# A change to a kernel

A Trainium2 kernel in raw Bass. Each change is traced through the code before it is run; then its result is given, and at the end why.

## The inputs

From the reference program:

~~~python
D_MODEL = 1024
BATCH = 1
SEQ = 128
DEPTH = 1
DEC_BATCH = 1
DEC_SEQ = 2048
PAST_LEN = 128
GRID_W = 64
D_MIX = D_MODEL
D_RNN = D_MIX // 2
D_HY = D_MIX - D_RNN
N_RNN_HEADS = 8
RNN_HEAD_DIM = D_RNN // N_RNN_HEADS
RG_CONV_W = 4
RG_C = 8.0
HY_CONV_W = 3
HY_ORDER = 2
HY_BANDS = 16
HY_EMB = 1 + 2 * HY_BANDS
HY_FH = 64
HY_DECAY_TARGET = 1e-2
HY_DECAY_PCT_SHORT = 0.3
HY_DECAY_PCT_LONG = 1.5
D_FF = ((8 * D_MODEL // 3 + 127) // 128) * 128
FFN_CONV_W = 3
D_IN = 2 * D_RNN + 3 * D_HY
N_MOD = 6
EPS = 1e-6
kernel_name = 'hymba_rglru_hyena_prefix_dit_step'
~~~

The reference program's inputs, by name, type and shape:

~~~text
x_prompt: float32 [1, 128, 1024]
x_sample: float32 [1, 2048, 1024]
state_rglru: float32 [1, 1, 2, 512]
c: float32 [1, 1024]
c_ctx: float32 [1024]
w_ada: float32 [1, 1024, 6144]
b_ada: float32 [1, 6144]
g_norm1: float32 [1, 1024]
g_norm2: float32 [1, 1024]
w_in: float32 [1, 1024, 2560]
rg_conv_w: float32 [1, 4, 512]
rg_conv_b: float32 [1, 512]
rg_gate_w: float32 [1, 2, 2, 8, 64, 64]
rg_gate_b: float32 [1, 2, 2, 512]
rg_a: float32 [1, 2, 512]
hy_conv_w: float32 [1, 3, 1536]
hy_conv_b: float32 [1, 1536]
hf_w1: float32 [1, 33, 64]
hf_b1: float32 [1, 64]
hf_w2: float32 [1, 64, 64]
hf_b2: float32 [1, 64]
hf_w3: float32 [1, 64, 2048]
hf_freq: float32 [1, 2, 64]
hy_bias: float32 [1, 2, 512]
g_rnn_out: float32 [1, 512]
g_hy_out: float32 [1, 512]
w_out: float32 [1, 1024, 1024]
w_up: float32 [1, 1024, 5632]
ffn_conv_w: float32 [1, 3, 3, 2816]
ffn_conv_b: float32 [1, 2816]
w_down: float32 [1, 2816, 1024]
g_final: float32 [1024]
~~~

## The kernel

This version passes the check below. Parts that the changes do not touch are left out, as marked.

~~~python
import math
from contextlib import ExitStack
import numpy as np
import concourse.bass as bass
from concourse import mybir
from concourse.alu_op_type import AluOpType as ALU
F32 = mybir.dt.float32
F32R = mybir.dt.float32r
ACT = mybir.ActivationFunctionType
P = 128
D_MODEL = 1024
KM = D_MODEL // P
# ... lines 13 to 17 left out
CT = D_RNN // P
# ... lines 19 to 21 left out
HY_EMB = 1 + 2 * HY_BANDS
# ... lines 23 to 30 left out
CTX_AT = SEQ_LAT
POS_LAT, POS_CTX = 2 * SEQ_LAT, 2 * SEQ_CTX
POS = POS_LAT + POS_CTX
POS_BLOCKS = [(s, min(512, POS - s)) for s in range(0, POS, 512)]
ROW_TILES = POS // P
# ... lines 36 to 42 left out
LAT, CTX = 0, 1
FILLED = {"mlp": 3, "constants": 5, "padded": 6, "gate_w": 7, "hyena": 9, "grid": 11}
ADA_EARLY = 2 * D_MODEL
LATE_W = 256
LATE_CHUNKS = (N_MOD * D_MODEL - ADA_EARLY) // LATE_W
LATE_PER_TILE = LATE_CHUNKS // CT
PAD_AT_LAT, PAD_AT_CTX = 2, 2 + SEQ_LAT + 3
PAD_LEN = PAD_AT_CTX + SEQ_CTX + 1
class Steps:
    def __init__(self, engine, sem, start=0):
        self.engine, self.sem, self.start, self.n = engine, sem, start, 0
# ... lines 54 to 68 left out
def norm_buffers(sb, norm_sems, tag, groups, sum_bank, rstd_banks, lent, lent_fold):
# ... lines 70 to 76 left out
    return {
# ... lines 78 to 84 left out
        "rstd": [bank.rearrange("p (g t) -> p g t", g=2) for bank in rstd_banks],
# ... lines 86 to 98 left out
def norm_scalar(nc, act, nb, shift, xh):
# ... lines 100 to 110 left out
    def high(b, k):
# ... lines 112 to 116 left out
        if shift is None:
            hi = nc.scalar.activation(xh[:, k, s:s + w], scaled, ACT.Copy)
# ... lines 119 to 134 left out
def norm_vector(nc, dve, nb, scale, shift, xh, xl):
# ... lines 136 to 155 left out
    def low(b, k):
# ... lines 157 to 161 left out
        if shift is None:
# ... lines 163 to 176 left out
def norm_gpsimd(nc, pool, nb, b):
# ... lines 178 to 180 left out
    for level in range(levels):
# ... lines 182 to 184 left out
        elif b:
            norm_wait(pool, nb, "summed", b)
        for g in range(groups):
            source, at, to = nb["fold"] if level else nb["square"], g * KM // groups, g * KM // groups // 2
            if level:
                at = to
            last = nc.gpsimd.tensor_tensor(nb["fold"][:, to:to + half, :w], source[:, at:at + half, :w],
                                           source[:, at + half:at + 2 * half, :w], ALU.add)
        norm_inc(last, nb, "folded")
def norm_tensor(pe, nb, ones, ident, first_product):
    groups = nb["groups"]
    def sums(b):
# ... lines 197 to 199 left out
        for g in range(groups):
            for tile in range(NORM_BLOCKS[b][1] // P):
                mm = pe.matmul(nb["sums"][:, 2 * g + tile:2 * g + tile + 1],
                               nb["fold"][:, g * KM // groups // 2, tile * P:tile * P + P], ones[:, 0:1],
                               start=True, stop=True)
        norm_inc(mm, nb, "summed")
    def spread(b):
# ... lines 207 to 209 left out
        for g in range(groups):
            for tile in range(NORM_BLOCKS[b][1] // P):
                at = 2 * g + tile
                mm = pe.matmul(nb["rstd"][b % 2][:, g, tile * P:tile * P + P],
                               nb["columns"][:, at:at + 1].broadcast_to([P, P]), ident[:], start=True, stop=True)
        norm_inc(mm, nb, "rstd_ready")
# ... lines 216 to 250 left out
def norm_and_weight_splits(nc, pool, nb, wb, units, zeroed=None, zero_ready=None):
# ... lines 252 to 255 left out
    if zeroed is not None:
# ... lines 257 to 268 left out
def modulation(nc, sem, d, keep):
# ... lines 270 to 276 left out
    with ExitStack() as ctx:
        def sb(name, shape, dt=F32):
            return ctx.enter_context(nc.sbuf_tensor(name, shape, dt))
# ... lines 280 to 285 left out
        hidden = sb("hidden", [P, POS])
# ... lines 287 to 289 left out
        ps = ctx.enter_context(nc.psum_tensor("mod_psum", [2, 2, 512], F32))
        turned = ctx.enter_context(nc.psum_tensor("mod_turned", [P, ADA_EARLY // P, 2], F32))
        ps_mlp = ctx.enter_context(nc.psum_tensor("mlp_psum", [P, 4, 512], F32))
# ... lines 293 to 307 left out
        with nc.Block() as block:
            @block.sync
            def _(sp):
# ... lines 311 to 324 left out
                sp.dma_start(d["hidden"], hidden[0:HY_FH]).then_inc(hidden_stored, 16)
                sp.wait_ge(hidden_stored, 16)
            @block.scalar
            def _(act):
# ... lines 329 to 342 left out
                def sine(n):
# ... lines 344 to 346 left out
                    out = feats if layer == 0 else hidden
# ... lines 348 to 354 left out
            def _(dve):
# ... lines 356 to 400 left out
                for n in range(len(flat) + 2):
# ... lines 402 to 405 left out
                    if done < chunks and n == chunk_after[done] + 3:
                        dve.wait_ge(chunk_done, done + 1)
                        at = done * width
                        nc.vector.tensor_tensor(rows[:, at:at + width], ps[:, done % 2, :], bias[:, at:at + width],
# ... lines 410 to 431 left out
            def _(pe):
# ... lines 433 to 443 left out
                for n, (layer, b) in enumerate(flat):
# ... lines 445 to 447 left out
                    if layer == 1:
                        pe.wait_ge(sine_done, flat.index((0, b)) + 1)
# ... lines 450 to 460 left out
def in_proj(nc, sem, d, keep):
    with ExitStack() as ctx:
        def sb(name, shape, dt=F32):
            return ctx.enter_context(nc.sbuf_tensor(name, shape, dt))
        def psum(name, shape, dt=F32):
            return ctx.enter_context(nc.psum_tensor(name, shape, dt))
# ... lines 467 to 479 left out
        with nc.Block() as block:
# ... lines 481 to 499 left out
            def _(act):
                norm_scalar(nc, act, nb, shift, xh)
                act.wait_ge(filled, FILLED["padded"])
                with act.Fori(0, N_CONV) as n:
                    for b, (s, w) in enumerate(TOKEN_BLOCKS):
                        act.wait_ge(wb["block_done"], n * NB + b + 1)
                        for at, width, m in segments(s, w):
                            to = at + (PAD_AT_LAT if m == LAT else PAD_AT_CTX - CTX_AT)
                            last = nc.scalar.activation(padded[:, to:to + width], banks[:, b, at - s:at - s + width],
                                                        ACT.Copy)
# ... lines 510 to 520 left out
            def _(dve):
# ... lines 522 to 524 left out
                with dve.Fori(0, N_CONV) as n:
# ... lines 526 to 528 left out
                    for tap in range(4):
                        weight = params[:, bass.ds(n * 4 + (cw0 + tap), 1)]
                        for to, at, width in ((0, 0, SEQ_LAT), (CTX_AT, PAD_AT_CTX - PAD_AT_LAT, SEQ_CTX)):
                            x, y = padded[:, at + tap:at + tap + width], result[:, to:to + width]
# ... lines 533 to 564 left out
def rglru(nc, sem, d, keep):
    RG_BANKS = 5
    with ExitStack() as ctx:
        def sb(name, shape, dt=F32):
            return ctx.enter_context(nc.sbuf_tensor(name, shape, dt))
# ... lines 570 to 575 left out
        banks = ctx.enter_context(nc.psum_tensor("rg_banks", [P, RG_BANKS, 512], F32))
        ada_sums = ctx.enter_context(nc.psum_tensor("late_sums", [2, 2, 512], F32))
        turned = ctx.enter_context(nc.psum_tensor("late_turned", [P, 256, 2], F32))
# ... lines 579 to 590 left out
        with nc.Block() as block:
# ... lines 592 to 655 left out
            def _(act):
# ... lines 657 to 668 left out
                def ada(c):
                    if c < LATE_CHUNKS:
                        act.wait_ge(ada_done, c + 1)
                        nc.scalar.activation(ada_rows[:, c % 2], ada_sums[:, c % 2, :LATE_W], ACT.Copy).then_inc(ada_row, 1)
                    if c:
                        act.wait_ge(ada_turned, c)
                        at = (ADA_EARLY + (c - 1) * LATE_W) // P
                        nc.scalar.activation(keep["mod"][:, at:at + LATE_W // P, :], turned[:, :LATE_W // P],
                                             ACT.Copy).then_inc(ada_out, 1)
                def decays(ct):
# ... lines 679 to 681 left out
                    for direction in range(2):
                        at = direction * CT + ct
                        n = 2 * ct + direction
                        gate = r[:, ct % 2, direction]
                        nc.scalar.activation(a[:, ct % 2, direction], gate, ACT.Exp,
                                             scale=keep["nsp8"][:, at:at + 1]).then_inc(decay_done, 1)
                        act.wait_ge(decay_done, 2 * n + 1)
                        nc.scalar.activation(gate, gate, ACT.Tanh, scale=keep["sp8"][:, at:at + 1]).then_inc(decay_done, 1)
# ... lines 690 to 744 left out
                        nc.vector.tensor_copy(states[:, ct, direction:direction + 1],
                                              s2[:, ct % 2, direction, end:end + 1]).then_inc(state_done, 1)
                    dve.wait_ge(state_done, 2 * ct + 2)
                    dve.wait_ge(y_loaded[ct % 2], ct // 2 * 16 + 16)
                    result = s2[:, ct % 2, 0]
                    nc.vector.tensor_tensor(result, result, s2[:, ct % 2, 1], ALU.add).then_inc(summed, 1)
                    dve.wait_ge(summed, ct + 1)
                    nc.vector.tensor_tensor(result, result, gy[:, ct % 2], ALU.mult).then_inc(out_ready, 1)
                for ct in range(CT):
                    one_less_squares(ct)
                    scans(ct)
                    if ct == CT - 1:
                        dve.wait_ge(ada_out, LATE_CHUNKS)
                        g0 = PARAMS["g2"][0]
                        gain = params[:, g0:g0 + KM].unsqueeze(2).broadcast_to([P, KM, 2])
                        nc.vector.scalar_tensor_tensor(out=keep["scale2"][:], in0=keep["mod"][:, SCALE2:SCALE2 + KM, :],
                                                       scalar=1.0, in1=gain, op0=ALU.add, op1=ALU.mult)
def interleave(*lists):
    keyed = [((i + 0.5) / len(x), n, i) for n, x in enumerate(lists) for i in range(len(x))]
    return [lists[n][i] for _, n, i in sorted(keyed)]
CONV_FORWARD = ([("turn_rows", j) for j in range(4)] + [("first", j) for j in range(8)]
                + [("turn_back", j) for j in range(8)] + [("second", j) for j in range(8)])
CONV_BACK = ([("back1", j) for j in range(8)] + [("turn_pairs", j) for j in range(8)]
             + [("back2", j) for j in range(4)])
def one_ahead(producer, consumer):
    return [(producer, 0)] + [x for j in range(8) for x in ((producer, j + 1), (consumer, j)) if x[1] < 8]
FILTER_FIRST, FILTER_SECOND = one_ahead("taps", "f_first"), one_ahead("f_turn_back", "f_second")
CTX_FORWARD = [("ctx_turn", 0), ("ctx_forward", 0)]
CTX_BACK = [("ctx_back", 0)]
CTX_TAPS, CTX_FILTER = [("ctx_taps", 0)], [("ctx_filter", 0)]
BATCHES = {"turn_rows": 4, "first": 8, "turn_back": 8, "second": 8, "back1": 8, "turn_pairs": 8, "back2": 4,
           "taps": 8, "f_first": 8, "f_turn_back": 8, "f_second": 8,
           "ctx_turn": 1, "ctx_forward": 1, "ctx_back": 1, "ctx_taps": 1, "ctx_filter": 1}
ONLY_FILTER = FILTER_FIRST[:8] + CTX_TAPS + FILTER_FIRST[8:] + FILTER_SECOND + CTX_FILTER
ONLY_CONV = interleave(CONV_FORWARD, CTX_FORWARD) + interleave(CONV_BACK, CTX_BACK)
def merge(pattern, conv, filter_, ctx):
    conv_left, filter_left = iter(conv), iter(filter_)
    merged = [next(conv_left if x == "c" else filter_left) for x in pattern]
    assert len(merged) == len(conv) + len(filter_)
    return interleave(merged, ctx)
BOTH = (merge("ccfcccffccfccfccfcfccfccfccfcfccfccfccfcfccf", CONV_FORWARD, FILTER_FIRST,
# ... lines 786 to 791 stand in the diff
            return ctx.enter_context(nc.sbuf_tensor(name, shape, dt))
        hidden = sb("hy_hidden", [P, POS])
        first_t, second_t = sb("first_table", [P, 256]), sb("second_table", [P, 32, P])
        f_first_t = sb("filter_first_table", [P, P])
        back1_t, back2_t = sb("back1_table", [P, 32, P]), sb("back2_table", [P, 64])
        ctx_fwd, ctx_inv = sb("ctx_forward_table", [P, 2, 2, P]), sb("ctx_back_table", [P, 2, P])
        decay = sb("decay", [P, ROW_TILES, P])
        w3 = sb("mlp_w3", [P, 2, P])
        v = sb("hy_v", [P, T])
        z = sb("hy_z", [P, T])
        gates = sb("hy_gates", [P, T])
        rows = sb("hy_rows", [P, 16, P])
        spectrum_c = sb("hy_by_channel", [P, 64, 64])
        spectrum_p = sb("hy_by_slot", [P, 32, P])
        swapped = sb("hy_swapped", [P, 2, 4, P])
        gated = swapped[:].rearrange("p j q c -> p j (q c)")
        taps = sb("taps", [P, 2, 4, P])
        f_by_channel = sb("f_by_channel", [P, 64, 64])
        f_by_slot = sb("f_by_slot", [P, 2, 4, P])
        f_re, f_im = sb("filter_re", [P, 32, P]), sb("filter_im", [P, 32, P])
# ... lines 812 to 819 stand in the diff
            sem(q) for q in ("hy_hidden_loaded", "first_table_loaded", "second_table_loaded", "hy_tables_loaded"))
        v_loaded, gates_loaded, z_stored = sem("hy_v_loaded"), sem("hy_gates_loaded"), sem("hy_z_stored")
        decay_loaded, w3_loaded = sem("decay_loaded"), sem("w3_loaded")
        swap_ready, cross_ready, slots_ready = sem("swap_ready"), sem("cross_ready"), sem("slots_ready")
        re_ready, im_step = sem("filter_re_ready"), sem("filter_im_step")
        biased, ctx_step, ctx_biased, ctx_copied = (sem(q) for q in ("hy_biased", "ctx_step", "ctx_biased", "ctx_copied"))
        params, ident = keep["params"], keep["ident"]
        hb0 = PARAMS["hy_b"][0]
        def tiled(t):
            return t.rearrange("p (t n) -> p t n", n=P)
        def each_turn(engine, batch, both=True):
            for stage, j in ONLY_FILTER:
                batch(stage, j, 0, 0, None, 0)
            with engine.Fori(0, CT - 1) as ct:
                for order in range(2):
                    for stage, j in BOTH:
                        batch(stage, j, ct, order, ct * 2 + order, ct * 2 + (order + 1))
            for order in range(2):
                for stage, j in (BOTH, ONLY_CONV)[order]:
                    batch(stage, j, CT - 1, order, 2 * (CT - 1) + order, 2 * (CT - 1) + order + 1)
        with nc.Block() as block:
            @block.sync
            def _(sp):
                def load_filter_inputs(ct):
                    sp.dma_start(decay[:], d["decay"][ct]).then_inc(decay_loaded, 16)
                    sp.dma_start(w3[:], d["mlp_w3"][ct]).then_inc(w3_loaded, 16)
                def load_v(ct):
                    sp.dma_start(v[:], d["pre"][ct + CT]).then_inc(v_loaded, 16)
                def load_gates(ct, order):
                    sp.dma_start(gates[:], d["pre"][ct + (2 + order) * CT]).then_inc(gates_loaded, 16)
                def wait_for_turn(turn):
                    sp.wait_ge(out["back2"], turn * 4 + 8)
                    sp.wait_ge(out["ctx_back"], turn + 2)
                def store_z(ct):
                    sp.dma_start(d["mixed"][ct + CT], z[:]).then_inc(z_stored, 16)
                for way in range(2):
                    half = slice(way * HY_FH, way * HY_FH + HY_FH)
                    to, of = tiled(hidden[half]), tiled(d["hidden"])
                    sp.dma_start(to[:, :32, half], of[:, :32, half]).then_inc(hidden_loaded, 16)
                    sp.dma_start(to[:, 32 + way], of[:, 32 + way]).then_inc(hidden_loaded, 16)
                load_filter_inputs(0)
                sp.dma_start(f_first_t[:], d["filter_first_table"]).then_inc(first_loaded, 16)
                sp.dma_start(first_t[:], d["first_table"]).then_inc(first_loaded, 16)
                sp.dma_start(second_t[:], d["second_table"]).then_inc(second_loaded, 16)
                for dst, src in ((ctx_fwd, "ctx_forward_table"), (ctx_inv, "ctx_back_table"),
                                 (back1_t, "back1_table"), (back2_t, "back2_table")):
                    sp.dma_start(dst[:], d[src]).then_inc(tables_loaded, 16)
                load_v(0)
                load_gates(0, 0)
                for ct in range(CT - 1):
                    sp.wait_ge(out["taps"], ct * 16 + 16)
                    sp.wait_ge(out["ctx_taps"], ct * 2 + 2)
                    load_filter_inputs(ct + 1)
                    wait_for_turn(ct * 2)
                    load_gates(ct, 1)
                    load_v(ct + 1)
                    wait_for_turn(ct * 2 + 1)
                    store_z(ct)
                    sp.wait_ge(z_stored, ct * 16 + 16)
                    load_gates(ct + 1, 0)
                wait_for_turn(2 * CT - 2)
                load_gates(CT - 1, 1)
                wait_for_turn(2 * CT - 1)
                store_z(CT - 1)
                sp.wait_ge(z_stored, 16 * CT)
            @block.tensor
            def _(pe):
                def batch(stage, j, ct, order, turn, f_turn):
                    if (stage, j) in CONV_CHAIN:
                        at = CONV_CHAIN.index((stage, j))
                        bank = conv_bank[:, at % 4, :]
# ... lines 891 to 896 stand in the diff
                            if order == 0:
                                pe.wait_ge(v_loaded, ct * 16 + 16)
                            else:
                                pe.wait_ge(out["back2"], turn * 4 + 4)
                        for q in range(4):
                            last = pe.transpose(four(bank)[:, q], (v, z)[order][:, 4 * j + q:SEQ_LAT:16], ident[:])
                    elif stage == "first":
                        pe.wait_ge(out["turn_rows"], turn * 4 + j // 2 + 1)
                        for q in range(2):
                            last = pe.matmul(bank[:, 256 * q:256 * q + 256], rows[:, 2 * j + q], first_t[:],
                                             start=True, stop=True)
                    elif stage == "turn_back":
                        if j == 0:
                            pe.wait_ge(out["first"], turn * 8 + 8)
                        for q in range(4):
                            g = 4 * j + q
                            last = pe.transpose(four(bank)[:, q], spectrum_c[:, 2 * g:2 * g + 2, :]
                                                .rearrange("p r b -> p (r b)"), ident[:])
                    elif stage == "second":
                        pe.wait_ge(out["turn_back"], turn * 8 + j + 1)
                        for q in range(4):
                            g = 4 * j + q
                            last = pe.matmul(four(bank)[:, q], second_t[:, g], spectrum_p[:, g], start=True, stop=True)
                    elif stage == "back1":
                        pe.wait_ge(slots_ready, turn * 8 + j + 1)
                        for q in range(4):
                            g = 4 * j + q
                            last = pe.matmul(four(bank)[:, q], spectrum_p[:, g], back1_t[:, g], start=True, stop=True)
                    elif stage == "turn_pairs":
                        if j == 0:
                            pe.wait_ge(out["back1"], turn * 8 + 8)
                        flat = spectrum_c[:].rearrange("p r b -> p (r b)")
                        for q in range(4):
                            g = 4 * j + q
                            last = pe.transpose(four(bank)[:, q], flat[:, g:4096:32], ident[:])
                    elif stage == "back2":
                        pe.wait_ge(out["turn_pairs"], turn * 8 + 2 * j + 2)
                        for q in range(8):
                            last = pe.matmul(bank[:, 64 * q:64 * q + 64], spectrum_p[:, 8 * j + q], back2_t[:],
                                             start=True, stop=True)
                    elif stage == "taps":
                        if j == 0:
                            pe.wait_ge(w3_loaded, f_ct(order, turn, ct) * 16 + 16)
# ... lines 940 to 982 stand in the diff
                            pe.wait_ge(v_loaded, ct * 16 + 16)
                        else:
                            pe.wait_ge(out["ctx_back"], turn + 1)
                        pe.wait_ge(out["ctx_filter"], turn + 1)
                        last = pe.transpose(ctx_bank[:, 0, :P], (v, z)[order][:, CTX_AT:T], ident[:])
                    elif stage == "ctx_forward":
                        pe.wait_ge(out["ctx_turn"], turn + 1)
                        for part in range(2):
                            last = pe.matmul(ctx_bank[:, 0, P * part:P * part + P], ctx_fwd[:, 0, part], ctx_rows[:],
                                             start=True, stop=True)
                    elif stage == "ctx_back":
                        pe.wait_ge(out["ctx_forward"], turn + 1)
                        pe.wait_ge(out["ctx_taps"], turn + 1)
                        for part in range(2):
                            last = pe.matmul(ctx_bank[:, 1, :P], ctx_y[:, part], ctx_inv[:, part],
                                             start=(part == 0), stop=(part == 1))
                    elif stage == "ctx_taps":
                        if turn is not None:
                            pe.wait_ge(out["ctx_back"], turn + 1)
                        for half in range(2):
                            last = pe.matmul(ctx_bank[:, 1, P * half:P * half + P],
                                             hidden[:, POS_LAT + half * P:POS_LAT + half * P + P],
                                             w3[:, f_order(order, turn)], start=True, stop=True)
                    elif stage == "ctx_filter":
                        pe.wait_ge(out["ctx_taps"], f_turn + 1)
                        if turn is not None:
                            pe.wait_ge(out["ctx_forward"], turn + 1)
                        else:
                            pe.wait_ge(tables_loaded, 16 * 4)
                        for part in range(2):
                            for half in range(2):
                                last = pe.matmul(ctx_bank[:, 0, P * part:P * part + P], ctx_fwd[:, half, part],
                                                 ctx_taps[:, half], start=(half == 0), stop=(half == 1))
                    last.then_inc(mm[stage], 1)
                each_turn(pe, batch)
            @block.scalar
            def _(act):
# ... lines 1020 to 1025 stand in the diff
                                             ACT.Copy).then_inc(out[stage], 1)
                    elif stage == "first":
                        act.wait_ge(mm[stage], turn * 8 + j + 1)
                        for q in range(2):
                            last = nc.scalar.activation(spectrum_c[:, :, 8 * j + 4 * q:8 * j + 4 * q + 4],
                                                        bank[:, 256 * q:256 * q + 256].rearrange("p (r b) -> p r b", b=4),
                                                        ACT.Copy)
                        last.then_inc(out[stage], 1)
                    elif stage == "f_first":
# ... lines 1035 to 1041 stand in the diff
                            act.wait_ge(out["back2"], turn * 4 + 4)
                        if j >= 2:
                            act.wait_ge(slots_ready, turn * 8 + j - 1)
                        to = swapped[:, j % 2].rearrange("p q c -> p (q c)")
                        nc.scalar.activation(to[0:64], bank[64:128], ACT.Copy)
                        nc.scalar.activation(to[64:128], bank[0:64], ACT.Copy).then_inc(swap_ready, 1)
                    elif stage == "back1":
                        act.wait_ge(mm[stage], turn * 8 + j + 1)
                        nc.scalar.activation(spectrum_c[:, 8 * j:8 * j + 8, :].rearrange("p r b -> p (r b)"), bank,
                                             ACT.Copy).then_inc(out[stage], 1)
# ... lines 1052 to 1062 stand in the diff
                    elif stage == "ctx_filter":
                        act.wait_ge(mm[stage], f_turn + 1)
                        nc.scalar.activation(ctx_f[:, 0], ctx_bank[:, 0, 0:P], ACT.Copy)
                        nc.scalar.activation(ctx_f[:, 1], ctx_bank[:, 0, P:2 * P], ACT.Copy)
                        nc.scalar.activation(ctx_f[:, 2], ctx_bank[:, 0, 0:P], ACT.Copy).then_inc(ctx_copied, 1)
                        act.wait_ge(ctx_copied, f_turn * 2 + 1)
                        nc.scalar.activation(ctx_f[0:1, 2], ctx_f[0:1, 1], ACT.Copy).then_inc(ctx_copied, 1)
                        act.wait_ge(ctx_copied, f_turn * 2 + 2)
                        nc.scalar.activation(ctx_f[0:1, 1], ctx_f[0:1, 1], ACT.Copy, scale=0.0).then_inc(out[stage], 1)
                each_turn(act, batch)
            @block.gpsimd
            def _(pool):
                nc.gpsimd.memset(tiled(hidden[HY_FH:])[:, :33, :HY_FH], 0.0)
                nc.gpsimd.memset(tiled(hidden[HY_FH:])[:, 32, HY_FH:], 0.0).then_inc(keep["filled"], 1)
# ... lines 1077 to 1082 stand in the diff
                    elif stage == "back2":
                        if j == 0:
                            pool.wait_ge(gates_loaded, turn * 16 + 16)
                        pool.wait_ge(biased, turn * 4 + j + 1)
                        at = slice(8 * j, 8 * j + 8)
                        view = lambda t: t.rearrange("p (m b) -> p m b", b=32)[:, :, at]
                        nc.gpsimd.tensor_tensor(view(z[:, :SEQ_LAT]), gated[:, j % 2].rearrange("p (m b) -> p m b", b=8),
                                                view(gates[:, :SEQ_LAT]), ALU.mult).then_inc(out[stage], 1)
                each_turn(pool, batch)
            @block.vector
            def _(dve):
# ... lines 1094 to 1105 stand in the diff
                        dve.wait_ge(out[stage], turn * 8 + j + 1)
                        dve.wait_ge(cross_ready, turn * 8 + j + 1)
                        nc.vector.tensor_tensor(spectrum_p[:, 4 * j:4 * j + 4], spectrum_p[:, 4 * j:4 * j + 4],
                                                swapped[:, j % 2], ALU.add).then_inc(slots_ready, 1)
                    elif stage == "back2":
                        dve.wait_ge(mm[stage], turn * 4 + j + 1)
                        if j >= 2:
                            dve.wait_ge(out[stage], turn * 4 + j + 3)
                        nc.vector.scalar_tensor_tensor(
                            out=gated[:, j % 2].rearrange("p (m b) -> p m b", b=8),
                            in0=(v, z)[order][:, :SEQ_LAT].rearrange("p (m b) -> p m b", b=32)[:, :, 8 * j:8 * j + 8], scalar=bias,
                            in1=bank.rearrange("p (b m) -> p m b", b=8), op0=ALU.mult, op1=ALU.add).then_inc(biased, 1)
                    elif stage == "taps":
                        if j == 0:
                            dve.wait_ge(decay_loaded, f_ct(order, turn, ct) * 16 + 16)
# ... lines 1121 to 1138 stand in the diff
                            nc.vector.memset(f_im[32:33, 0], 0.0)
                            nc.vector.memset(f_im[96:97, 0], 0.0).then_inc(im_step, 1)
                            dve.wait_ge(im_step, f_turn * 2 + 2)
                            dve.sem_inc(out[stage], 1)
                        else:
                            last.then_inc(out[stage], 1)
                    elif stage == "ctx_taps":
                        dve.wait_ge(mm[stage], f_turn + 1)
                        nc.vector.tensor_tensor(flat4(ctx_taps[:]), ctx_bank[:, 1, 0:2 * P], flat4(decay[:, 32:34]),
                                                ALU.mult).then_inc(out[stage], 1)
                    elif stage == "ctx_forward":
                        dve.wait_ge(mm[stage], turn + 1)
                        u_re, u_im = ctx_bank[:, 0, 0:P], ctx_bank[:, 0, P:2 * P]
                        for part, (p, q, op) in enumerate(((0, 1, ALU.subtract), (1, 2, ALU.add))):
                            done = turn * 4 + 2 * part
                            nc.vector.tensor_tensor(ctx_y[:, part], u_re, ctx_f[:, p], ALU.mult)
                            nc.vector.tensor_tensor(ctx_tmp[:, part], u_im, ctx_f[:, q], ALU.mult).then_inc(ctx_step, 1)
                            dve.wait_ge(ctx_step, done + 1)
                            last = nc.vector.tensor_tensor(ctx_y[:, part], ctx_y[:, part], ctx_tmp[:, part], op)
                            last.then_inc(ctx_step, 1)
                        dve.wait_ge(ctx_step, turn * 4 + 4)
                        dve.sem_inc(out[stage], 1)
                    elif stage == "ctx_back":
                        dve.wait_ge(mm[stage], turn + 1)
                        dve.wait_ge(gates_loaded, turn * 16 + 16)
                        nc.vector.scalar_tensor_tensor(out=ctx_tmp[:, 0], in0=(v, z)[order][:, CTX_AT:], scalar=bias,
                                                       in1=ctx_bank[:, 1, :P], op0=ALU.mult, op1=ALU.add).then_inc(ctx_biased, 1)
                        dve.wait_ge(ctx_biased, turn + 1)
                        nc.vector.tensor_tensor(z[:, CTX_AT:], ctx_tmp[:, 0], gates[:, CTX_AT:],
                                                ALU.mult).then_inc(out[stage], 1)
                nc.vector.memset(tiled(hidden[0:HY_FH])[:, :32, HY_FH:], 0.0)
                nc.vector.memset(tiled(hidden[0:HY_FH])[:, 33], 0.0).then_inc(keep["filled"], 1)
                dve.sem_inc(out["ctx_back"], 1)
                each_turn(dve, batch)
def f_order(order, turn):
    return 0 if turn is None else 1 - order
def f_ct(order, turn, ct):
    return 0 if turn is None else ct + order
def out_proj(nc, sem, d, keep):
    with ExitStack() as ctx:
        def sb(name, shape, dt=F32):
            return ctx.enter_context(nc.sbuf_tensor(name, shape, dt))
        def psum(name, shape, dt=F32):
            return ctx.enter_context(nc.psum_tensor(name, shape, dt))
# ... lines 1183 to 1193 left out
        with nc.Block() as block:
# ... lines 1195 to 1239 left out
            def _(dve):
                norm_vector(nc, dve, nb, gain, None, xh, xl)
                for n in range(KM):
                    dve.wait_ge(x_loaded[n % 2], n // 2 * 16 + 16)
                    for b, (s, w) in enumerate(TOKEN_BLOCKS):
                        dve.wait_ge(wb["block_done"], n * NB + b + 1)
                        for at, width, m in segments(s, w):
                            last = nc.vector.scalar_tensor_tensor(
                                out=x[:, n % 2, at:at + width], in0=banks[:, b, at - s:at - s + width],
                                scalar=mod[:, GATE1 + n, m:m + 1], in1=x[:, n % 2, at:at + width],
                                op0=ALU.mult, op1=ALU.add)
                        last.then_inc(added, 1)
def ffn_up(nc, sem, d, keep):
    pitch = GRID_W + 2
    with ExitStack() as ctx:
        def sb(name, shape, dt=F32):
            return ctx.enter_context(nc.sbuf_tensor(name, shape, dt))
        def psum(name, shape, dt=F32):
            return ctx.enter_context(nc.psum_tensor(name, shape, dt))
# ... lines 1259 to 1274 left out
        taps = [(dy, dx) for dy in range(3) for dx in range(3)]
        with nc.Block() as block:
# ... lines 1277 to 1295 left out
            def _(act):
# ... lines 1297 to 1299 left out
                def tile(f, gate_unit):
                    for b, (s, w) in enumerate(TOKEN_BLOCKS):
                        act.wait_ge(wb["block_done"], f * 2 * NB + (gate_unit * NB + b + 1))
                        for at, width, m in segments(s, w):
                            source = gate_bank[:, b % 2, at - s:at - s + width]
                            if m == LAT:
                                y = at // GRID_W + 1
                                last = nc.scalar.activation(grid[:, y:y + width // GRID_W, 1:1 + GRID_W],
                                                            source.rearrange("p (y x) -> p y x", x=GRID_W), ACT.Copy)
                            else:
                                last = nc.scalar.activation(line[:, 1:1 + SEQ_CTX], source, ACT.Copy)
# ... lines 1311 to 1321 left out
            def _(dve):
                norm_vector(nc, dve, nb, keep["scale2"], shift, xh, xl)
                dve.sem_inc(h_stored, 16)
                def tile(f, factor_unit):
                    own = Steps(dve, tap_done, f * (len(taps) - 1) + 3 * N_CONV)
                    dve.wait_ge(gate_out, f * NB + (2 + NB))
                    dve.wait_ge(h_stored, f * 16 + 16)
                    for n, (dy, dx) in enumerate(taps):
# ... lines 1330 to 1346 left out
                        if n < len(taps) - 1:
# ... lines 1348 to 1385 left out
def ffn_down(nc, sem, d, keep):
    with ExitStack() as ctx:
        def sb(name, shape, dt=F32):
            return ctx.enter_context(nc.sbuf_tensor(name, shape, dt))
# ... lines 1390 to 1396 left out
        banks = ctx.enter_context(nc.psum_tensor("down_banks", [P, KM, 512], F32))
# ... lines 1398 to 1422 left out
        with nc.Block() as block_:
# ... lines 1424 to 1474 left out
            def _(act):
                def h_high(block, k):
# ... lines 1477 to 1479 left out
                    nc.scalar.activation(hh[:, k % 2], h[:, slot], ACT.Copy).then_inc(h_hi, 1)
# ... lines 1481 to 1487 left out
                for k in range(KF):
                    act.wait_ge(w_loaded[k % 3], 16 * (k // 3 + 1))
                    nc.scalar.activation(wh[:, k], stages[k % 3], ACT.Copy).then_inc(w_hi, 1)
# ... lines 1491 to 1508 left out
            def _(dve):
# ... lines 1510 to 1513 left out
                def add_residual(block, last_block=False):
                    dve.wait_ge(x_loaded, block * 16 + 16)
                    for m in range(KM):
                        dve.wait_ge(k_done, block * per_block + (per_block + KF + m))
                        for at, w, which in pieces(last_block):
                            last = nc.vector.scalar_tensor_tensor(
                                out=x[:, m, at:at + w], in0=banks[:, m, at:at + w],
                                scalar=mod[:, GATE2 + m, which:which + 1], in1=x[:, m, at:at + w],
# ... lines 1522 to 1612 left out
def filter_tables():
# ... lines 1614 to 1616 left out
    feats, decay = np.zeros((HY_EMB, POS), f32), np.zeros((CT, P, ROW_TILES, P), f32)
    m = np.arange(P)
    for rt in range(ROW_TILES):
        if rt < 32:
            slot = 2 * rt + m % 2
            length, n = SEQ_LAT, 64 * (m // 2) + slot // 4 + 16 * (slot % 4)
        else:
            length, n = SEQ_CTX, 128 * (rt - 32) + m
# ... lines 1625 to 1628 left out
        feats[:, rt * P:rt * P + P] = np.concatenate([t[:, None], np.cos(angle), np.sin(angle)], 1).T
        row = np.exp(-t[:, None] * deltas[None, :])
        row[n == length] = 0.0
        decay[:, :, rt, :] = row.reshape(P, CT, P).transpose(1, 0, 2)
    return feats, decay
def build(nc, d):
    with ExitStack() as ctx:
        def sem(name):
            return ctx.enter_context(nc.semaphore(name))
        keep = {name: ctx.enter_context(nc.sbuf_tensor(name, shape, F32)) for name, shape in (
# ... lines 1639 to 1655 left out
def units(w, order=None):
    k, n = w.shape
    u = w.reshape(k // P, P, n // P, P).transpose(2, 1, 0, 3)
    return np.ascontiguousarray(u if order is None else u[order])
def layout(x_prompt, x_sample, state_rglru, c, c_ctx, w_ada, b_ada, g_norm1, g_norm2, w_in, rg_conv_w, rg_conv_b,
# ... lines 1661 to 1677 left out
    feats, decay = filter_tables()
    up = units(w_up[0])
    arrays = {
# ... lines 1681 to 1693 left out
        "ident": np.eye(P, dtype=f32), "feats": feats, "decay": decay,
# ... lines 1695 to 1699 left out
SCRATCH = {"pre": [N_IN, P, T], "mixed": [KM, P, T], "x1": [KM, P, T], "hidden_ff": [KF, P, T], "hidden": [HY_FH, POS]}
# ... lines 1701 to 1716 left out
~~~

## The check

Each version is built for the chip and then run in the instruction-level simulator with its race detector on. The run must end, and the outputs must be finite and agree with the reference within bounds. A version can fail by a data race, a semaphore race, a deadlock, NaN or inf, wrong values, a read of memory that it has not written, or a refusal by the build. The simulator fills memory that was never written with NaN and refuses most reads of bytes that still belong to an earlier tile.

## Change 1, to the kernel above

~~~diff
--- before.py
+++ after.py
@@ -786,6 +786,7 @@
               [CTX_FORWARD[0], CTX_TAPS[0], CTX_FORWARD[1]])
         + merge("ccfcfcfcfccfcfccffccccffcccffccffcff", CONV_BACK, FILTER_SECOND, [CTX_BACK[0], CTX_FILTER[0]]))
 CONV_CHAIN = CONV_FORWARD + CONV_BACK
+FILTER_CHAIN = FILTER_FIRST + FILTER_SECOND
 def hyena(nc, sem, d, keep):
     with ExitStack() as ctx:
         def sb(name, shape, dt=F32):
@@ -812,8 +813,8 @@
         ctx_rows, ctx_y, ctx_tmp = sb("ctx_rows", [P, P]), sb("ctx_y", [P, 2, P]), sb("ctx_tmp", [P, 2, P])
         ctx_taps, ctx_f = sb("ctx_taps", [P, 2, P]), sb("ctx_f", [P, 3, P])
         conv_bank = ctx.enter_context(nc.psum_tensor("conv_bank", [P, 4, 512], F32))
-        filter_bank = ctx.enter_context(nc.psum_tensor("filter_bank", [P, 2, 512], F32))
-        ctx_bank = ctx.enter_context(nc.psum_tensor("ctx_bank", [P, 2, 512], F32))
+        filter_bank = ctx.enter_context(nc.psum_tensor("filter_bank", [P, 3, 512], F32))
+        ctx_bank = ctx.enter_context(nc.psum_tensor("ctx_bank", [P, 512], F32)).rearrange("p (r c) -> p r c", r=2)
         mm = {q: sem(f"{q}_mm") for q in BATCHES}
         out = {q: sem(f"{q}_out") for q in BATCHES}
         hidden_loaded, first_loaded, second_loaded, tables_loaded = (
@@ -891,6 +892,18 @@
                         if at >= 4:
                             before, jb = CONV_CHAIN[at - 4]
                             pe.wait_ge(out[before], turn * BATCHES[before] + jb + 1)
+                    elif (stage, j) in FILTER_CHAIN:
+                        at = FILTER_CHAIN.index((stage, j))
+                        bank = filter_bank[:, at % 3]
+                        before, jb = FILTER_CHAIN[at - 3]
+                        if at >= 3:
+                            pe.wait_ge(out[before], f_turn * 8 + (jb + 1))
+                            if before == "f_second":
+                                pe.wait_ge(re_ready, f_turn * 9 + (jb + 2))
+                        elif turn is not None:
+                            pe.wait_ge(out[before], f_turn * 8 + (jb - 7))
+                            if before == "f_second":
+                                pe.wait_ge(re_ready, f_turn * 9 + (jb - 7))
                     four = lambda t: t.rearrange("p (q c) -> p q c", q=4)
                     if stage == "turn_rows":
                         if j == 0:
@@ -940,43 +953,30 @@
                             if turn is None:
                                 pe.wait_ge(keep["filled"], FILLED["hyena"])
                                 pe.wait_ge(hidden_loaded, 16 * 4)
-                            else:
-                                pe.wait_ge(out["f_turn_back"], f_turn * 8)
-                        else:
-                            pe.wait_ge(out["taps"], f_turn * 8 + j)
                         for q in range(4):
                             rt = 4 * j + q
-                            last = pe.matmul(four(filter_bank[:, 0])[:, q], hidden[:, rt * P:rt * P + P],
+                            last = pe.matmul(four(bank)[:, q], hidden[:, rt * P:rt * P + P],
                                              w3[:, f_order(order, turn)], start=True, stop=True)
                     elif stage == "f_first":
                         pe.wait_ge(out["taps"], f_turn * 8 + j + 1)
                         if turn is None and j == 0:
                             pe.wait_ge(first_loaded, 32)
-                        if j == 0 and turn is not None:
-                            pe.wait_ge(out["f_second"], f_turn * 8)
-                        elif j:
-                            pe.wait_ge(out["f_first"], f_turn * 8 + j)
                         for q in range(4):
-                            last = pe.matmul(filter_bank[:, 1, P * q:P * q + P], taps[:, j % 2, q], f_first_t[:],
+                            last = pe.matmul(four(bank)[:, q], taps[:, j % 2, q], f_first_t[:],
                                              start=True, stop=True)
                     elif stage == "f_turn_back":
                         if j == 0:
                             pe.wait_ge(out["f_first"], f_turn * 8 + 8)
-                            pe.wait_ge(out["taps"], f_turn * 8 + 8)
-                        else:
-                            pe.wait_ge(out["f_turn_back"], f_turn * 8 + j)
                         for q in range(4):
                             g = 4 * j + q
-                            last = pe.transpose(four(filter_bank[:, 0])[:, q], f_by_channel[:, 2 * g:2 * g + 2, :]
+                            last = pe.transpose(four(bank)[:, q], f_by_channel[:, 2 * g:2 * g + 2, :]
                                                 .rearrange("p r b -> p (r b)"), ident[:])
                     elif stage == "f_second":
                         pe.wait_ge(out["f_turn_back"], f_turn * 8 + j + 1)
                         if turn is None and j == 0:
                             pe.wait_ge(second_loaded, 16)
-                        if j:
-                            pe.wait_ge(out["f_second"], f_turn * 8 + j)
                         for q in range(4):
-                            last = pe.matmul(four(filter_bank[:, 1])[:, q], second_t[:, 4 * j + q], f_by_slot[:, j % 2, q],
+                            last = pe.matmul(four(bank)[:, q], second_t[:, 4 * j + q], f_by_slot[:, j % 2, q],
                                              start=True, stop=True)
                     elif stage == "ctx_turn":
                         if order == 0:
@@ -1020,6 +1020,7 @@
                 def batch(stage, j, ct, order, turn, f_turn):
                     at = CONV_CHAIN.index((stage, j)) if (stage, j) in CONV_CHAIN else 0
                     bank = conv_bank[:, at % 4, :]
+                    filtered = filter_bank[:, FILTER_CHAIN.index((stage, j)) % 3] if (stage, j) in FILTER_CHAIN else None
                     if stage == "turn_rows":
                         act.wait_ge(mm[stage], turn * 4 + j + 1)
                         nc.scalar.activation(rows[:, 4 * j:4 * j + 4].rearrange("p q c -> p (q c)"), bank,
@@ -1035,7 +1036,7 @@
                         act.wait_ge(mm[stage], f_turn * 8 + j + 1)
                         nc.scalar.activation(
                             f_by_channel[:, :, 8 * j:8 * j + 8].rearrange("p r (q b) -> p r q b", b=2),
-                            filter_bank[:, 1].rearrange("p (q r b) -> p r q b", q=4, b=2), ACT.Copy).then_inc(out[stage], 1)
+                            filtered.rearrange("p (q r b) -> p r q b", q=4, b=2), ACT.Copy).then_inc(out[stage], 1)
                     elif stage == "second":
                         act.wait_ge(mm[stage], turn * 8 + j + 1)
                         if j == 0:
@@ -1052,11 +1053,11 @@
                     elif stage == "f_second":
                         act.wait_ge(mm[stage], f_turn * 8 + j + 1)
                         to = f_re[:, 4 * j:4 * j + 4].rearrange("p q c -> p (q c)")
-                        nc.scalar.activation(to[0:64], filter_bank[0:64, 1], ACT.Copy)
-                        last = nc.scalar.activation(to[64:128], filter_bank[0:64, 1], ACT.Copy).then_inc(re_ready, 1)
+                        nc.scalar.activation(to[0:64], filtered[0:64], ACT.Copy)
+                        last = nc.scalar.activation(to[64:128], filtered[0:64], ACT.Copy).then_inc(re_ready, 1)
                         if j == 0:
                             act.wait_ge(re_ready, f_turn * 9 + 1)
-                            nc.scalar.activation(f_re[96:97, 0], filter_bank[96:97, 1, 0:P], ACT.Copy).then_inc(re_ready, 1)
+                            nc.scalar.activation(f_re[96:97, 0], filtered[96:97, 0:P], ACT.Copy).then_inc(re_ready, 1)
                     elif stage == "ctx_turn":
                         act.wait_ge(mm[stage], turn + 1)
                         nc.scalar.activation(ctx_rows[:], ctx_bank[:, 0, :P], ACT.Copy).then_inc(out[stage], 1)
@@ -1077,6 +1078,8 @@
                 pool.sem_inc(out["back2"], 4)
                 def batch(stage, j, ct, order, turn, f_turn):
                     if stage == "second":
+                        if j == 0:
+                            pool.wait_ge(out["f_second"], turn * 8 + 8)
                         pool.wait_ge(swap_ready, turn * 8 + j + 1)
                         nc.gpsimd.tensor_tensor(swapped[:, j % 2], swapped[:, j % 2], f_im[:, 4 * j:4 * j + 4],
                                                 ALU.mult).then_inc(cross_ready, 1)
@@ -1094,12 +1097,15 @@
                 def batch(stage, j, ct, order, turn, f_turn):
                     at = CONV_CHAIN.index((stage, j)) if (stage, j) in CONV_CHAIN else 0
                     bank = conv_bank[:, at % 4, :]
+                    filtered = filter_bank[:, FILTER_CHAIN.index((stage, j)) % 3] if (stage, j) in FILTER_CHAIN else None
                     bias = params[:, bass.ds(ct + (hb0 + order * CT), 1)]
                     flat4 = lambda t: t.rearrange("p q c -> p (q c)")
                     if stage in ("turn_back", "turn_pairs"):
                         dve.wait_ge(mm[stage], turn * 8 + j + 1)
                         nc.vector.tensor_copy(flat4(spectrum_p[:, 4 * j:4 * j + 4]), bank).then_inc(out[stage], 1)
                     elif stage == "second":
+                        if j == 0:
+                            dve.wait_ge(re_ready, turn * 9 + 9)
                         dve.wait_ge(swap_ready, turn * 8 + j + 1)
                         nc.vector.tensor_tensor(flat4(spectrum_p[:, 4 * j:4 * j + 4]), bank, flat4(f_re[:, 4 * j:4 * j + 4]),
                                                 ALU.mult).then_inc(out[stage], 1)
@@ -1121,18 +1127,18 @@
                         dve.wait_ge(mm[stage], f_turn * 8 + j + 1)
                         if j >= 2:
                             dve.wait_ge(mm["f_first"], f_turn * 8 + j - 1)
-                        nc.vector.tensor_tensor(flat4(taps[:, j % 2]), filter_bank[:, 0], flat4(decay[:, 4 * j:4 * j + 4]),
+                        nc.vector.tensor_tensor(flat4(taps[:, j % 2]), filtered, flat4(decay[:, 4 * j:4 * j + 4]),
                                                 ALU.mult).then_inc(out[stage], 1)
                     elif stage == "f_turn_back":
                         dve.wait_ge(mm[stage], f_turn * 8 + j + 1)
                         if j >= 2:
                             dve.wait_ge(mm["f_second"], f_turn * 8 + j - 1)
-                        nc.vector.tensor_copy(flat4(f_by_slot[:, j % 2]), filter_bank[:, 0]).then_inc(out[stage], 1)
+                        nc.vector.tensor_copy(flat4(f_by_slot[:, j % 2]), filtered).then_inc(out[stage], 1)
                     elif stage == "f_second":
-                        dve.wait_ge(re_ready, f_turn * 9 + j + 2)
+                        dve.wait_ge(mm[stage], f_turn * 8 + j + 1)
                         to = flat4(f_im[:, 4 * j:4 * j + 4])
-                        nc.vector.tensor_copy(to[64:128], filter_bank[64:128, 1])
-                        last = nc.vector.tensor_scalar(to[0:64], filter_bank[64:128, 1], -1.0, None, ALU.mult)
+                        nc.vector.tensor_copy(to[64:128], filtered[64:128])
+                        last = nc.vector.tensor_scalar(to[0:64], filtered[64:128], -1.0, None, ALU.mult)
                         if j == 0:
                             last.then_inc(im_step, 1)
                             dve.wait_ge(im_step, f_turn * 2 + 1)
~~~

### Trace

1. Hunks in order.
- `FILTER_CHAIN` is defined: 32 entries.
- `filter_bank` grows from 2 to 3 banks. `ctx_bank` shrinks from 2 banks to one, viewed as two 256-column halves. PSUM total is 4+3+1 = 8 banks.
- PE gets `at % 3` bank choice with waits on `FILTER_CHAIN[at - 3]`; taps, f_first, f_turn_back and f_second lose their own waits.
- ACT and DVE use `filtered`. Pool waits `out["f_second"]`, and DVE waits `re_ready`, before `second`. DVE's f_second wait changes from `re_ready` to `mm[stage]`.

2. Chain contents. `one_ahead` gives indices 0 taps0, 1 taps1, 2 f_first0, 3 taps2, 4 f_first1, ..., 13 taps7, 14 f_first6, 15 f_first7. Then come 16 ftb0, 17 ftb1, 18 fs0, 19 ftb2, ..., 28 fs5, 29 ftb7, 30 fs6, 31 fs7.

3. Within one pass: at=3 (taps2, bank 0) waits for taps0's `out` at f_turn*8+1, and bank 0 was last used by at=0. At=21 (ftb3, bank 0) waits for fs0: `out` f_turn*8+1 and `re_ready` f_turn*9+2. ACT gives fs0 two increments (2), fs1 reaches 3, and so on to fs7 at 9, so jb+2 is right. Inside a pass every wait names the bank's last user.

4. Across passes: does at-3 still name the same bank? The chain has 32 entries and 32 mod 3 = 2, so the rotation does not close.
- at=0 uses bank 0. Bank 0's last user is at=30 (30%3=0), fs6. The code waits for `FILTER_CHAIN[-3]` = 29, ftb7 (bank 2): `out["f_turn_back"]` >= f_turn*8.
- at=1 uses bank 1, last used by at=31, fs7. The wait is for fs6: `out` f_turn*8-1, `re_ready` f_turn*9-1, one short of fs7.
- at=2 uses bank 2, last used by 29. It waits for fs7, which is enough.

5. Could another PE wait cover taps0? Take the first case, turn=0, f_turn=1. PE order is fs6, fs7, ctx_filter, turn_rows0, turn_rows1, taps0.
- fs7 waits `out["f_turn_back"]` 8 and, by chain 28, fs5's readers.
- ctx_filter waits `out["ctx_taps"]` 1 and the tables.
- turn_rows0 waits `v_loaded` 16; turn_rows1 waits nothing, as at < 4.
- taps0 waits `w3_loaded` and ftb7's 8.
None follows DVE's or ACT's reads of fs6 in bank 0. `f_ct(0, 0, 0)` = 0, so `w3_loaded` is 16, the first load. The write `four(bank)[:, q]` into bank 0 is unordered with `filtered[0:64]` on ACT and `filtered[64:128]` on DVE for fs6.

6. A middle turn: order 1 waits `out["back2"]` turn*4+4. In the pattern back2_3 is item 33 and fs6 item 34, so pool's back2_3 does not imply that DVE or ACT finished item 34. The gap recurs. The removed block had `out["f_second"], f_turn*8` before f_first0 and ftb7's wait before taps0, matching fixed banks 1 and 0; those no longer match.

7. DVE f_second now waits only for `mm[stage]`. For j>=1 ACT reads partitions 0-63 and DVE 64-127 of one bank: different quadrants, which the Trainium skill's PSUM page says may overlap. For j=0 ACT also reads `filtered[96:97, 0:P]`, quadrant 3, while DVE reads `filtered[64:128]`. The old wait of `re_ready` f_turn*9+2 ordered these; now nothing does. The same page counts two engines' reads of one bank and quadrant as a `PSUM_COLLISION`. This is met in the first pass, at fs0 (at=18, bank 0), before taps0 of step 5.

8. `ctx_bank` halves now share a bank. Item positions in the first merge: ctx_turn falls after item 6, ctx_taps after 21, ctx_forward after 36.
- ACT's ctx_turn read against PE ctx_taps: PE turn_back0 at item 19 waits `out["first"]` turn*8+8, and ACT's first7 at 17 follows ctx_turn. ACT is strict FIFO, so this is ordered.
- DVE's ctx_taps read against PE ctx_forward: second2 at 34 waits turn_back2, item 22 on DVE. Ordered.
- Second merge: ctx_back after item 8, ctx_filter after 26. fs3 at 22 waits ftb3 at 13, so DVE's ctx_back read is over.
- ctx_turn waits `out["ctx_filter"]`, and ctx_back waits `out["ctx_forward"]`. The accumulation pairs in ctx_filter and ctx_back are adjacent on PE, so no foreign `start` clears bits between.

9. Removed waits also carried transitive order. Old fs7 waited for fs6's DVE `out` (item 34), which covered DVE's back2_3 (item 33, conv bank 3). Now fs7 waits fs5 (31) and ftb7 (32). In an order-0 turn with ct>=1, turn_rows3 writes conv bank 3 at item 4. Before it come `v_loaded` and taps0's ftb7 wait, neither past item 33; that read is uncovered as well.

10. Added waits: pool at second0 needs `out["f_second"]` turn*8+8, giving 8 at turn 0, all from ONLY_FILTER. DVE needs `re_ready` turn*9+9 = 9, also all earlier. ACT and DVE reach these without needing later PE work. Chain waits always name earlier entries in every list, so no cycle forms. These also protect f_re and f_im. The waits are monotone, each of these semaphores is raised by one engine, and DVE's `sem_inc` on `out["f_second"]` comes after its own `im_step` wait, so no semaphore race appears.

11. Operands: `filtered[0:64]` and `filtered[96:97, 0:P]` start on quadrant boundaries; the shape [P, 512] fits one bank. `ctx_bank` rearranged is still indexed as three dims. `bank` is defined for filter stages on PE. Nothing for the build to refuse is visible.

12. Weighing: the quadrant-3 double read at fs0 is met first, then the taps0 write over bank 0 while fs6 is possibly still read, then taps1 over fs7's bank and turn_rows3 over conv bank 3. All are unordered accesses to PSUM, independent of timing luck for a detector that follows semaphores. Values might come out right in simulated time, but the taps0/fs6 pair has no ordering path. The forecast is a data race.

Verdict before the run: it fails with a data race (chance of passing: 4 in 100).

### Result

The version failed with a data race.

~~~text
PsumBankConflict: PSUM bank conflict (core 0): Activation READ(filter_bank) and the earlier DVE READ(filter_bank) both use PSUM bank 4, partitions 96-127, and nothing orders them: the earlier instruction is DVE instruction #463 and engine Activation is only synchronized with DVE instructions through #460.
Prior Instruction I-5902 : DVE TensorScalarPtr out=[dt.float32@filter_im_set:[[4096, 64], [1, 512]]] in=[dt.float32@filter_bank_set+98304:[[1536, 64], [1, 512]], -1] op0=AluOpType.mult reverse0=False op1=AluOpType.bypass reverse1=False apply_transpose=False is_tensor_scalar_addr=False is_scalar_tensor_tensor=False is_tensor_tensor_scan=False negate_second_output=False  update:S[filter_im_step]++1
Current Instruction I-5069 : ACT Activation wait:S[filter_re_ready]>=1 out=[dt.float32@filter_re_set+393216:[[4096, 1], [1, 128]]] in=[dt.float32@filter_bank_set+147456:[[1536, 1], [1, 128]], 0, 1, 0] func=ActivationFunctionType.Copy  update:S[filter_re_ready]++1
~~~

## Trying a fix

Step 7 found it: DVE #463 reads `filtered[64:128]` unordered with ACT's `filtered[96:97, 0:P]`, bank 4, partitions 96-127. At j 0 DVE must await `re_ready` f_turn*9+2. The patch also closes steps 4 and 9: `at` 0 to 2 and `turn_rows` await their banks' last readers.

~~~diff
--- before.py
+++ after.py
@@ -902,4 +902,5 @@
                                 pe.wait_ge(re_ready, f_turn * 9 + (jb + 2))
                         elif turn is not None:
+                            before, jb = FILTER_CHAIN[(30, 31, 29)[at]]
                             pe.wait_ge(out[before], f_turn * 8 + (jb - 7))
                             if before == "f_second":
@@ -910,6 +911,5 @@
                             if order == 0:
                                 pe.wait_ge(v_loaded, ct * 16 + 16)
-                            else:
-                                pe.wait_ge(out["back2"], turn * 4 + 4)
+                            pe.wait_ge(out["back2"], turn * 4 + 4)
                         for q in range(4):
                             last = pe.transpose(four(bank)[:, q], (v, z)[order][:, 4 * j + q:SEQ_LAT:16], ident[:])
@@ -1137,4 +1137,6 @@
                     elif stage == "f_second":
                         dve.wait_ge(mm[stage], f_turn * 8 + j + 1)
+                        if j == 0:
+                            dve.wait_ge(re_ready, f_turn * 9 + 2)
                         to = flat4(f_im[:, 4 * j:4 * j + 4])
                         nc.vector.tensor_copy(to[64:128], filtered[64:128])
~~~

ACT's three reads of f_second 0 now end before DVE reads. Entries 0, 1 and 2 wait for entries 30, 31 and 29, with `re_ready` at f_turn*9-1 and f_turn*9 for the first two. `turn_rows` waits for pool's last `back2`, which follows DVE's reads of all four conv banks. Every added wait names earlier work, so no deadlock is expected. The remaining risk is an order that the removed waits carried, above all in the shared `ctx_bank`. Chance of passing: 86 in 100.

The patched version passed the check.

The run confirms that the patched version passes; it was not run on a chip. The `re_ready` wait at j 0 cures the reported conflict. No run tested the `turn_rows` hunk alone. The `turn_rows` hunk orders more than needed: once taps0 waits for fs6, DVE's read of back2_3 is already covered before turn_rows3. It gives up the overlap of an order-0 turn's first `turn_rows` with the previous turn's `back2`. No further place needs mending.

## Why change 1 failed

The rule comes from the Trainium skill's PSUM page: two engines' accesses to one bank and 32-partition quadrant must be ordered, reads included. Before the change, DVE's own `re_ready` wait kept these lines apart; `mm[stage]` shows only that PE has finished. For j > 0 the engines read different quadrants and need no such wait. On a chip, overlap of these reads raises `PSUM_COLLISION` and mostly returns wrong data.

The trace in hindsight. The forecast was right, and step 7 decided it. The message settles only that step. The wrap faults of steps 4 to 6 stand in the code, and the run ended before it reached them. The patched version lacks them. Step 9's uncovered read of conv bank 3, also not run, is closed there twice: by the added `out["back2"]` wait, and by taps0's wait for fs6, since fs6's DVE `out` at item 34 follows back2_3 at item 33 and taps0 at item 2 precedes turn_rows3 at item 4.

To carry over. When PSUM slots are rotated and old waits are swapped for new ones, compare every pair of engines that touch a bank and quadrant, reads against reads too, including the special case at j = 0. Check also that every write at the wrap is ordered after the reads of its bank's last use, whichever wait provides that order.
